# A change to a kernel

A Trainium2 kernel in raw Bass. Each change is traced through the code before it is run; then its result is given, and at the end why.

## The inputs

From the reference program:

~~~python
D_MODEL = 1024
BATCH = 1
SEQ = 512
DEPTH = 1
A_HEADS = 8
A_HEAD_DIM = 64
A_WIDTH = A_HEADS * A_HEAD_DIM
MOBA_BLOCK = 256
MOBA_TOPK = 3
MOBA_QCHUNK = 32
ROPE_THETA = 10000.0
B_HEADS = 4
B_HEAD_DIM = 128
B_WIDTH = B_HEADS * B_HEAD_DIM
MLSTM_CHUNK = 64
CONV_WIDTH = 4
D_FF = ((8 * D_MODEL + 3 * 256 - 1) // (3 * 256)) * 256
NORM_EPS = 1e-6
IN_SIZES = [A_WIDTH, A_WIDTH, A_WIDTH,
            2 * B_WIDTH,
            B_WIDTH, B_WIDTH,
            B_HEADS, B_HEADS,
            D_MODEL, D_MODEL]
IN_WIDTH = sum(IN_SIZES)
IN_SPLITS = [int(s) for s in np.cumsum(IN_SIZES)[:-1]]
CHUNK = 64
QBLK = 128
A_QBLK = CHUNK
HEAD_DIM = 64
A_DIM = A_HEADS * HEAD_DIM
IDX_HEADS = 8
IDX_DIM = 64
TOPK_MAX = 256
B_HEADS_2 = 8
B_DIM = B_HEADS_2 * HEAD_DIM
C_HEADS = 4
C_HEAD_DIM = 128
C_DIM = C_HEADS * C_HEAD_DIM
N_MEM = 256
N_BRANCH = 3
D_FF_2 = ((8 * D_MODEL // 3 + 255) // 256) * 256
REL_BUCKETS = 32
REL_MAX_DIST = 128
EPS = 1e-6
N_IN = sum(SPLIT_SIZES)
def setup_inputs(seed=0):
    out = dict(first_inputs(seed))
    for name, value in second_inputs(seed + 1).items():
        if name != "x":
            out[name + "_2"] = value
    return out
def setup_inputs(seed=0):
    import zlib
    import numpy as np
    out = dict(_drawn_inputs(seed))
    spreads = {}
    factors = {'b_igate': 64.0,
     'mlstm_norm_g': 3.429,
     'b_gate_2': 8.0,
     'g_mem_2': 8.0,
     'g_mix_post_2': 3.449,
     'g_ffn_pre_2': 3.342,
     'g_ffn_post_2': 16.196,
     'rel_bias_2': 4.226}
    for name, (base, spread) in spreads.items():
        noise = np.random.default_rng([zlib.crc32(name.encode()), seed]).standard_normal(out[name].shape)
        drawn = base * np.exp(spread * noise) if base else spread * noise
        out[name] = __import__('jax').numpy.asarray(drawn.astype(out[name].dtype))
    for name, factor in factors.items():
        out[name] = (out[name] * factor).astype(out[name].dtype)
    return out
~~~

## The kernel

This version passes the check below. Parts that the changes do not touch are left out, as marked.

~~~python
from contextlib import ExitStack, contextmanager
from itertools import product
import numpy as np
import concourse.bass as bass
from concourse import mybir
from concourse.alu_op_type import AluOpType as ALU
F32 = mybir.dt.float32
F32R = mybir.dt.float32r
BF16 = mybir.dt.bfloat16
ACT = mybir.ActivationFunctionType
AX = mybir.AxisListType
P = 128
T = 512
QT = T // P
DM = 1024
KT = DM // P
# ... lines 17 to 49 left out
TAB = {}
_c = 0
for _name, _n in [("ident", P), ("ones", P), ("negtri", P), ("negones", P), ("before", P), ("upto", P),
# ... lines 53 to 65 left out
    def step(self, ins):
        self.mark(ins)
        self.eng.wait_ge(self.sem, self.value())
# ... lines 69 to 80 left out
def build(nc, stream, xT, memT, vecs, tabs, relb, outT):
    with ExitStack() as ctx, ExitStack() as work:
# ... lines 83 to 100 left out
        hT = fixed("hT", [P, KT, T], F32)
# ... lines 102 to 115 left out
        ident = kept[:, TAB["ident"]:TAB["ident"] + P]
# ... lines 117 to 159 left out
        y2a_lo = ar("y2a_lo", [P, 4, T], F32R, 32)
        cq = ar("cq", [P, 4, T], F32, 48)
        y2c_hi = ar("y2c_hi", [P, 4, T], F32R, 48)
        y2c_lo = ar("y2c_lo", [P, 4, T], F32R, 56)
        iq = ar("iq", [P, 4, T], F32, 64)
        ik = ar("ik", [P, T], F32, 72)
        iwt = ar("iwt", [NHA, T], F32, 99)
        KEYS = [P * (t + 1) for t in range(QT)]
        WOFF = [0, 0, KEYS[1], KEYS[1] + KEYS[2]]
        score = ar("score", [P, WOFF[3] + KEYS[3]], F32, 74)
        MOFF = [0, KEYS[0], KEYS[0] + KEYS[1], KEYS[0] + KEYS[1] + KEYS[2]]
        pick = ar("pick", [P, MOFF[3] + KEYS[3]], BF16, 80)
        top8 = ar("top8", [P, 8], F32, 78.75)
        bias = ar("bias", [P, NHA, T], F32, 83)
        st = [ar(f"st{i}", [P, T], F32, 64 + 2 * i) for i in range(4)]
        m2_hi = ar("m2_hi", [P, KT, T], F32R, 83)
        m2_lo = ar("m2_lo", [P, KT, T], F32R, 64)
        g2b = ar("g2b", [P, KT, T], F32, 64)
        o2 = ar("o2", [P, KT, T], F32, 0)
        soft = [st[2], st[3], tmp[4], tmp[5]]
        soft_lo = [ar("soft_lo0", [P, T], F32R, 68), ar("soft_lo1", [P, T], F32R, 70),
                   ar("soft_lo2", [P, T], F32R, 99 + 8), ar("soft_lo3", [P, T], F32R, 99 + 10)]
        ex = [st[0], st[1], ar("ex2", [P, T], F32, 74), ar("ex3", [P, T], F32, 76)]
        soft_hi = [ar(f"soft_hi{i}", [P, T], F32R, at_kib) for i, at_kib in enumerate((64, 66, 74, 76))]
        sum_tiles = [[tmp[2], tmp[3]], [at("sum2", [P, T], F32, mk_at), at("sum3", [P, T], F32, mk_at + 2 * K)]]
        def sums(e, n, c0, c1):
            x = sum_tiles[e][n % 2]
            return x[:, c0 - 3 * P:c1 - 3 * P] if n == 0 else x[:, c0:c1]
        sticks = [tmp[0], tmp[1], at("stick2", [P, T], F32, mv_at), at("stick3", [P, T], F32, mv_at + 2 * K)]
        HALF = T // 2
        late_sq = ar("late_sq", [P, 4, HALF], F32, 88)
        t_even = ar("t_even", [P, KT // 2, HALF], F32, 92)
        LATE = [6, 7, 0, 1]
        fw_hi = ar("fw_hi", [P, 3, DM], F32R, 40)
        fw_lo = ar("fw_lo", [P, 3, DM], F32R, 52)
        ffn_sq = ar("ffn_sq", [P, KT, T], F32, 20)
        second_hi = ar("second_hi", [P, KT, T], F32R, 24)
        second_lo = ar("second_lo", [P, KT, T], F32R, 40)
        first_sq = ar("first_sq", [P, T], F32, 24)
        blank = ar("blank", [P, T], BF16, 26)
        first_hi = ar("first_hi", [P, KT, T], F32R, 56)
        first_lo = ar("first_lo", [P, KT, T], F32R, 72)
        VB_BANKS = [0, 1, 6, 7]
        BLANKS = 9
        zero_l = ar("zero_l", [P, P], BF16, 72)
        zero_r = ar("zero_r", [P, T], BF16, 73)
        tab_in = ar("tab_in", [P, 2 * P], F32, 96)
        buckets = ar("buckets", [32, 640], F32, 0)
        relb_in = ar("relb_in", [32, NHA], F32, 3)
        gvals = ar("gvals", [NHA, 640], F32, 4)
        ps = ctx.enter_context(nc.psum_tensor("ps", [P, 8, T], F32))
        def late_out(n, half):
            return ps[:, 2 + n // 2, HALF * (n % 2):HALF * (n % 2) + HALF] if half == 0 else ps[:, LATE[n], HALF:T]
        late_rs = [ps[:, 5, 0:HALF], ps[:, 3, 0:HALF]]
# ... lines 214 to 219 stand in the diff
        landed = [sem(f"landed{s}") for s in range(R)]
        hi_ready = sem("hi_ready")
        lo_ready = sem("lo_ready")
        w_used = sem("w_used")
        bank_free = [sem(f"bank_free{b}") for b in range(8)]
        loads = {n: sem(f"ld_{n}") for n in ("x0", "x1", "x2", "x4", "x6", "w_first", "mem", "vec", "kept", "masks", "rope", "bias_in", "g1", "g2", "bias", "ikdup",
                                          "m_rows", "spread0", "spread1", "turned0", "turned1")}
        dve_step = sem("dve_step")
        act_step = sem("act_step")
        pe_step = sem("pe_step")
        consts = sem("consts")
        nsem = {}
        def named(n):
            if n not in nsem:
                nsem[n] = sem(n)
            return nsem[n]
        out_done = sem("out_done")
        NORMS = ["n_mix", "n_ffn", "n_mem", "n_fin", "n_mix2", "n_post2", "n_ffn2", "n_fpost2"]
        SPLITS = ["n_mix", "n_ffn", "n_mem", "n_mix2", "n_ffn2"]
        SCALED = ["n_mix", "n_mem", "n_mix2"]
        PER_NORM = {"sq": KT, "add": KT - 1, "ms": 1, "rs": 1}
        OTHER_SUMS = {"n_post2": {"sq": 5, "add": 4, "ms": 2, "rs": 2},
                      "n_ffn2": {"sq": 2 * KT, "add": KT - 1, "ms": 1, "rs": 1}}
        def of_norm(name, kind, value):
            if kind in PER_NORM:
                before_it = sum(OTHER_SUMS.get(n, PER_NORM)[kind] for n in NORMS[:NORMS.index(name)])
            else:
                before_it = (SCALED if kind == "u" else SPLITS).index(name) * KT
            return named("norm_" + kind), before_it + value
        def of_attention(name, kind, value):
            steps, outputs = {"moba": (0, 0), "mem": (32, 4), "dsa": (48, 8)}[name]
            return named("attention" + kind), (outputs if kind in ("_y", "_yhi") else steps) + value
        A_STEPS = [(2 * p + e, t) for p in range(NHA // 2) for t in range(QT) for e in range(2)]
        C_STEPS = [(h, t) for h in range(NHB) for t in range(QT)]
        B_STEPS = [(2 * p + e, i) for p in range(NHA // 2) for i in reversed(range(QT)) for e in range(2)]
        BY_VECTOR = FIRST["aq"] + AHEAD, FIRST["aq"] + AHEAD + 8
        I_STEPS = [(t, h) for t in range(1, QT) for h in range(NHA)]
        block = work.enter_context(nc.Block())
        RMS_BANK = 7
        upto_ps = ps[:, 6, 0:P]
        def pair_bank(h):
            return 6 + (h // 2) % 2
        def stick_bank(s):
            return 2 + s % 6
        def index_bank(s):
            return 2 + s % 6
        post_rs = [ps[:, 3, 0:HALF], ps[:, 7, 0:HALF]]
        post_t = [ps[:, 4, 0:HALF], ps[:, 5, 0:HALF]]
        HALF_BANKS = [1, 4, 5, 6, 7, 0]
        half_sq = [ps[:, 3, HALF:T], ps[:, 2, HALF:T]]
        HALVES = [slice(0, HALF), slice(HALF, T)]
        FIRST_FFN2 = [1, 6, 0]
        def ffn2_banks(pair):
            return [(1, 6), (0, 7), (4, 5)][pair]
# ... lines 274 to 288 left out
        def _(sp):
            sp.dma_start(w_raw[:, 0, 0:T], stream[0, :, 0:T]).then_inc(loads["w_first"], 16)
            sp.dma_start(hT[:, 0], xT[:, 0]).then_inc(loads["x0"], 16)
            sp.dma_start(w_raw[:, 0, T:2 * T], stream[0, :, T:2 * T]).then_inc(landed[0], 16)
            sp.dma_start(hT[:, 1], xT[:, 1]).then_inc(loads["x1"], 16)
            sp.dma_start(hT[:, 2:4], xT[:, 2:4]).then_inc(loads["x2"], 16)
            sp.dma_start(w_raw[:, 1], stream[1]).then_inc(landed[1], 16)
            for k in (4, 6):
                sp.dma_start(hT[:, k:k + 2], xT[:, k:k + 2]).then_inc(loads[f"x{k}"], 16)
# ... lines 298 to 317 left out
            for half in range(2):
                cols = slice(HALF * half, HALF * half + HALF)
                for i, k in enumerate(LAST[half]):
                    sp.wait_ge(named("y_odd" if i % 2 else "y_even"), KT // 2 * half + i // 2 + 1)
                    sp.dma_start(outT[:, k, cols], hT[:, k, cols]).then_inc(out_done, 16)
            sp.wait_ge(out_done, 16 * 2 * KT)
        @block.gpsimd
        def _(pool):
# ... lines 326 to 354 left out
            for half in range(2):
                cols = slice(HALF * half, HALF * half + HALF)
                for i, k in enumerate(LAST[half]):
                    if i % 2:
                        continue
                    pool.wait_ge(named("y_scaled"), KT * half + i + 1)
                    pool.tensor_tensor(hT[:, k, cols], hT[:, k, cols], t_even[:, i // 2], ALU.add)\
                        .then_inc(named("y_even"), 1)
        @block.tensor
        def _(pe):
# ... lines 365 to 414 left out
            def token_unit(t, j, banks, xh, xl, midway=None):
                pe.wait_ge(lo_ready, t + 1)
                for k2 in range(2):
                    if midway and k2 == 1:
                        midway()
                    for i, b in enumerate(banks):
# ... lines 421 to 446 left out
            def tiles(name, n, xh, xl, cols=T, ready=None):
                u = FIRST[name]
                if ready:
                    two_units(u, xh, xl, cols, ready)
                for j in range(2 if ready else 0, n):
                    tile_unit(u + j, (u + j) % R, j % 2, xh, xl, cols)
# ... lines 453 to 510 left out
            def softmax_attention(name, steps, head_q, head_k, keys, values, extra, out_of, opens, ready, between,
# ... lines 512 to 518 left out
                for g in range(turns + 2):
# ... lines 520 to 545 left out
                    if g < turns:
                        for e in range(2):
                            adds = extra(steps[2 * g + e][1])
                            for j, (c0, c1, add) in enumerate(adds):
# ... lines 550 to 559 left out
                    if 1 <= g <= turns:
                        if g == 1:
                            settle([4, 5])
                        for e in range(2):
                            s = 2 * (g - 1) + e
                            pe.wait_ge(*of_attention(name, "_pn", s + 1))
                            for kb in range(keys[steps[s][1]] // P):
                                m = pe.transpose(ps[:, 4 + e, kb * P:kb * P + P],
                                                 pr[s % 4][:, kb * P:kb * P + P], ident)
# ... lines 569 to 650 left out
            for j in range(8):
                t = FIRST["qa"] + j
                tile_unit(t, t % R, j % 2, u_hi, u_lo)
                if j == 5:
                    pe.wait_ge(named("rows_done"), 1)
                    acquire(2)
                    for q in range(QT):
                        m = pe.matmul(ps[:, 2, NHB * q:NHB * q + NHB], rows[:, 3, q * P:q * P + P], ident[0:4, 0:4],
# ... lines 659 to 742 left out
            for t in range(QT):
                m = pe.matmul(ps[:, 6, NHA * t:NHA * t + NHA], iwt[:, t * P:t * P + P], ident[0:NHA, 0:NHA],
# ... lines 745 to 836 left out
            with repeat(pe, 4, [(uses[b], 2) for b in range(4)]) as i:
                for j, kind in enumerate("ggaggc"):
# ... lines 839 to 847 left out
            def half_norm(half):
                acquire(2)
                pe.wait_ge(named("post2_add"), 3 * half + 3)
                pe.matmul(ps[:, 2, 0:HALF], ones, tmp[2][:, HALVES[half]], start=True, stop=True)\
                  .then_inc(named("norm_ms"), 1)
            for half, cols in enumerate(HALVES):
                for j in (5, 6, 7):
# ... lines 855 to 857 left out
                    for k in range(KT):
# ... lines 859 to 861 left out
                        m = split_mm(ps[:, b, 0:HALF], w_hi[:, t % R, c], w_lo[:, t % R, c], m2_hi[:, k, cols],
                                     m2_lo[:, k, cols], k == 0, k == KT - 1)
                    m.then_inc(named("out2_a") if half == 0 else w_used, 1)
            def ffn2_part(j, half, ks):
                t, b, cols = FIRST["ffn2"] + j, FIRST_FFN2[j], HALVES[half]
# ... lines 867 to 869 left out
                for k in ks:
                    pe.wait_ge(*of_norm("n_ffn2", "lo", KT * half + k + 1))
                    c = slice(k * P, k * P + P)
                    m = split_mm(ps[:, b, cols], fw_hi[:, j, c], fw_lo[:, j, c], u_hi[:, k, cols],
                                 u_lo[:, k, cols], k == 0, k == KT - 1)
# ... lines 875 to 895 left out
                pe.matmul(ps[:, 2, :], ones, ffn_sq[:, 0], start=True, stop=True).then_inc(named("norm_ms"), 1)
            t = FIRST["ffn2"] + 4
            tile_unit(t, t % R, ffn2_banks(2)[0], u_hi, u_lo, midway=ffn2_norm)
            tiles_loop("ffn2", 44, u_hi, u_lo, None, banks=ffn2_banks, made=5, later=ffn2_banks)
            down("down2a", [2, 3, 4, 5], named("ffn2_a"))
            u = FIRST["down2b"]
            def late_unit(j, slot, a, n, k2, out, x0, x1, start, stop):
                c = slice(k2 * T + n * P, k2 * T + n * P + P)
                w_h, w_l = w_hi[:, slot, c], w_lo[:, slot, c]
                pe.matmul(out, w_h, a(a_hi)[:, x0:x1], start=start, stop=False, skip_group_check=True)
                pe.matmul(out, w_h, a(a_lo)[:, x0:x1], start=False, stop=False, skip_group_check=True)
                return pe.matmul(out, w_l, a(a_hi)[:, x0:x1], start=False, stop=stop, skip_group_check=True)
            def whole(j, t, slot, a_of, first=False):
                pe.wait_ge(lo_ready, t + 1)
                for k2 in range(2):
                    for n in range(4):
                        if first and k2 == 0:
                            acquire(LATE[n])
                        m = late_unit(j, slot, a_of(k2), n, k2, ps[:, LATE[n], :], 0, T, first and k2 == 0, False)
                m.then_inc(w_used, 1)
            def fixed_a(j):
                return lambda k2: lambda x: x[:, 2 * j + k2]
            whole(0, u, u % R, fixed_a(0), first=True)
            with pe.Fori(0, 2) as i:
                for j in range(R):
                    def moving_a(k2, j=j):
                        return lambda x: x[:, bass.ds(i * (2 * R) + (2 * (1 + j) + k2), 1)].rearrange("p a n -> p (a n)")
                    whole(1 + j, i * R + (u + 1 + j), (u + 1 + j) % R, moving_a)
            whole(7, u + 7, (u + 7) % R, fixed_a(7))
            acquire(2)
            acquire(3)
            for j in (8, 9, 10):
                pe.wait_ge(lo_ready, u + j + 1)
                for n, k2 in (sorted(product(range(4), range(2))) if j == 10 else
                              [(n, k2) for k2 in range(2) for n in range(4)]):
                    m = late_unit(j, (u + j) % R, fixed_a(j)(k2), n, k2, late_out(n, 0), 0, HALF,
                                  j == 8 and k2 == 0 and n % 2 == 0, j == 10 and k2 == 1 and n % 2 == 1)
                    if j == 10 and k2 == 1 and n % 2 == 1:
                        m.then_inc(named("late_a"), 1)
            pe.wait_ge(named("late_taken"), 4)
            for j in (8, 9, 10):
                for i, (n, k2) in enumerate(sorted(product(range(4), range(2))) if j == 10 else
                                            [(n, k2) for k2 in range(2) for n in range(4)]):
                    if j == 8 and i == 7:
                        acquire(4)
                        pe.wait_ge(*of_norm("n_fpost2", "add", 7))
                        pe.matmul(ps[:, 4, 0:HALF], ones, tmp[2][:, 0:HALF], start=True, stop=True)\
                          .then_inc(named("norm_ms"), 1)
                        pe.matmul(ps[:, 2, 0:HALF], ones, tmp[2][:, HALF:T], start=True, stop=False)
                    m = late_unit(j, (u + j) % R, fixed_a(j)(k2), n, k2, late_out(n, 1), HALF, T,
                                  False, j == 10 and k2 == 1)
                    if j == 10 and k2 == 1:
                        m.then_inc(named("late_b"), 1)
            pe.wait_ge(*of_norm("n_fpost2", "add", 9))
# ... lines 950 to 955 stand in the diff
            def exponentials():
                act.preload_act_table_set("natural_log_exp_and_others")
            def sigmoids():
                act.preload_act_table_set("sigmoid_and_others")
            def feed(t, slot, turn):
                act.wait_ge(landed[slot], 16 * turn + 16)
                if not (isinstance(t, int) and t < R):
                    act.wait_ge(w_used, t - (R - 1))
                act.activation(w_hi[:, slot], w_raw[:, slot], ACT.Copy).then_inc(hi_ready, 1)
            def feed_after(t):
                if t + AHEAD < UNITS:
                    feed(t + AHEAD, (t + AHEAD) % R, (t + AHEAD) // R)
            def feed_loop(u, j, i, per):
                t = u + j + AHEAD
                feed(i * per + t, t % R, i * (per // R) + t // R)
            def norm_act(name, src, n):
                for k in range(KT):
                    square(name, src, n, k)
                root(name, n)
            def square(name, src, n, k):
                if k == 0:
                    own.step(act.activation(tmp[2][:, 0:n], src(k), ACT.Square))
                    act.sem_inc(named("norm_sq"), 1)
                else:
                    if k >= 3:
                        act.wait_ge(*of_norm(name, "add", k - 2))
                    act.activation(square_at(name, k)[:, 0:n], src(k), ACT.Square).then_inc(named("norm_sq"), 1)
            def root(name, n, b=2, parts=1, dst=None):
                act.wait_ge(*of_norm(name, "ms", parts))
                own.step(act.activation(tmp[3][:, 0:n], ps[:, b, 0:n], ACT.Ln, scale=1.0 / DM, bias=small[:, 8:9]))
                act.sem_inc(bank_free[b], 1)
                act.activation(tmp[3][:, 0:n] if dst is None else dst, tmp[3][:, 0:n], ACT.Exp, scale=-0.5)\
                   .then_inc(named("norm_rs"), 1)
            def raw_hi(name, gain, k):
                act.activation(u_hi[:, k], hT[:, k], ACT.Copy, scale=vec[:, VEC[gain] + k:VEC[gain] + k + 1])\
                   .then_inc(named("norm_hi"), 1)
            def norm_hi(name, dst, n):
                for k in range(KT):
                    norm_hi_tile(name, dst, n, k)
            def norm_hi_tile(name, dst, n, k):
                act.wait_ge(*of_norm(name, "u", k + 1))
                act.activation(dst[:, k], scaled(name, k), ACT.Copy).then_inc(named("norm_hi"), 1)
            def copies(name, n, dst, scale=1.0, fed=0, first=0):
                for j in range(n):
                    t = FIRST[name] + j
                    if j >= fed:
                        feed_after(t)
                    act.wait_ge(w_used, t + 1)
                    b = first + j % 2
                    own.step(act.activation(dst(j), ps[:, b, :], ACT.Copy, scale=scale))
                    act.sem_inc(bank_free[b], 1)
                    act.sem_inc(named(name + "_copied"), 1)
            def token_copies(name, banks, dst):
                for j in range(4):
                    feed_after(FIRST[name] + j)
                act.wait_ge(w_used, FIRST[name] + 4)
                for i, b in enumerate(banks):
                    own.step(act.activation(dst[:, i], ps[:, b, :], ACT.Copy))
# ... lines 1014 to 1035 left out
            def softmax_act(name, steps, keys, biased, opens_after, yhi, between, after_turn=None, pr=probs, prT=probsT):
                turns = len(steps) // 2
                for g in range(turns + 2):
# ... lines 1039 to 1051 left out
                    if 1 <= g <= turns:
                        for e in range(2):
# ... lines 1054 to 1058 left out
                            act.activation(prT[e][:, 0:nk], ps[:, 4 + e, 0:nk], ACT.Copy)\
                               .then_inc(named("attention_pt"), 1)
                    if g >= 2:
                        s = 2 * (g - 2) + 1
                        if opens_after(*steps[s]) is not None:
                            y, b = opens_after(*steps[s])
                            act.wait_ge(*of_attention(name, "_av", s + 1))
                            act.activation(yhi[:, y], ps[:, b, :], ACT.Copy).then_inc(named("attention_yhi"), 1)
# ... lines 1067 to 1072 left out
            def first_raw(k):
                if f"x{k}" in loads:
                    act.wait_ge(loads[f"x{k}"], 16)
                act.activation(first_hi[:, k], hT[:, k], ACT.Copy, scale=vec[:, VEC["mix"] + k:VEC["mix"] + k + 1])\
                   .then_inc(named("first_hi"), 1)
            def first_square(k):
                if k >= 3:
                    act.wait_ge(*of_norm("n_mix", "add", k - 2))
                act.activation(first_square_at(k), hT[:, k], ACT.Square).then_inc(named("norm_sq"), 1)
            rs_col = tmp[5][:, 0:4 * QT]
            def vb_copy(i):
# ... lines 1084 to 1087 left out
                own.step(act.activation(vb[:, i], ps[:, VB_BANKS[i], :], ACT.Copy, scale=rs_col[:, 4 * i:4 * i + 1]))
# ... lines 1089 to 1091 left out
            act.activation(w_hi[:, 0, 0:T], w_raw[:, 0, 0:T], ACT.Copy).then_inc(named("first_w_hi"), 1)
# ... lines 1093 to 1095 left out
            act.activation(w_hi[:, 0, T:2 * T], w_raw[:, 0, T:2 * T], ACT.Copy).then_inc(hi_ready, 1)
# ... lines 1097 to 1099 left out
            act.activation(w_hi[:, 1, 0:T], w_raw[:, 1, 0:T], ACT.Copy).then_inc(named("first_w_hi"), 1)
            act.activation(w_hi[:, 1, T:2 * T], w_raw[:, 1, T:2 * T], ACT.Copy).then_inc(hi_ready, 1)
# ... lines 1102 to 1125 left out
            act.activation(identb[:, :], ident, ACT.Copy).then_inc(consts, 1)
            act.activation(maska[:, :], tab_in[:, 0:P], ACT.Copy).then_inc(consts, 1)
            act.activation(maskb[:, :], tab_in[:, P:2 * P], ACT.Copy).then_inc(consts, 1)
            act.activation(negtri_r[:, :], negtri, ACT.Copy).then_inc(consts, 1)
            t = FIRST["gif"]
            act.wait_ge(w_used, t + 1)
            own.step(act.activation(rows[:, 0, :], ps[0:4, 0, :], ACT.Copy))
            own.step(act.activation(rows[:, 1, :], ps[32:36, 0, :], ACT.Copy))
# ... lines 1134 to 1136 left out
            own.step(act.activation(gvals[:, 0:320], ps[0:NHA, 6, 0:320], ACT.Copy))
            act.sem_inc(bank_free[6], 1)
            own.step(act.activation(gvals[:, 320:640], ps[0:NHA, 7, 0:320], ACT.Copy))
# ... lines 1140 to 1186 left out
            for j in range(8):
# ... lines 1188 to 1194 left out
                own.step(act.activation(tmp[j % 2][:, :], ps[:, j % 2, :], ACT.Copy,
# ... lines 1196 to 1201 left out
                if j == 6:
                    act.wait_ge(named("acol_ps"), 1)
                    own.step(act.activation(acol[:, :], ps[:, 2, 0:QT * NHB], ACT.Copy, scale=-1.0))
                    act.sem_inc(bank_free[2], 1)
                    act.activation(upto_ps, upto, ACT.Copy).then_inc(named("upto_in"), 1)
# ... lines 1207 to 1214 left out
            def head_out(h):
                act.wait_ge(named("ml_y"), h + 1)
                act.activation(yb_hi[:, h], tmp[5][:, :], ACT.Copy).then_inc(named("yb_hi"), 1)
# ... lines 1218 to 1253 left out
            def merge_act():
# ... lines 1255 to 1264 left out
                with repeat(act, 4, [(own, 4), (used, 4)]) as i:
                    for j, kind in enumerate("ggaggc"):
# ... lines 1267 to 1290 left out
            out_act("out1", "n_ffn", lambda k: hT[:, k], "ffn")
# ... lines 1292 to 1330 left out
            down_act("down1a", "n_fin", lambda k: hT[:, k], 0, memory_split)
            down_act("down1b", "n_fin", lambda k: hT[:, k], 1)
            def mk_copy(j):
                act.wait_ge(w_used, FIRST["mk"] + j + 1)
                own.step(act.activation(mk[:, j, :], ps[:, 4 + j, 0:MEM], ACT.Copy))
                act.sem_inc(bank_free[4 + j], 1)
                act.sem_inc(named("mk_copied"), 1)
            def second_raw(k):
                act.wait_ge(named("fin_x"), k + 1)
                act.activation(second_hi[:, k], hT[:, k], ACT.Copy, scale=vec[:, VEC["mix2"] + k:VEC["mix2"] + k + 1])\
# ... lines 1341 to 1346 left out
            for k in range(KT):
                act.wait_ge(named("fin_x"), k + 1)
                square("n_mix2", lambda k: hT[:, k], T, k)
# ... lines 1350 to 1364 left out
            for k in range(KT):
                if k == 2:
                    act.wait_ge(w_used, FIRST["mv"] + 4)
                    feed_after(FIRST["iq"])
                    for i in range(2):
                        own.step(act.activation(mv[:, i], ps[:, 4 + i, :], ACT.Copy))
# ... lines 1371 to 1378 left out
            for j in (2, 3):
# ... lines 1380 to 1382 left out
                own.step(act.activation(iq[:, j, :], ps[:, 2 + j, :], ACT.Copy))
# ... lines 1384 to 1388 left out
            own.step(act.activation(ik[0:64, :], ps[0:64, 0, :], ACT.Copy))
            act.dma_start(ik[64:128, :], ik[0:64, :]).then_inc(loads["ikdup"], 16)
            own.step(act.activation(iwt[:, :], ps[64:64 + NHA, 0, :], ACT.Copy))
# ... lines 1392 to 1396 left out
            own.step(act.activation(iws[:, :], ps[:, 6, 0:QT * NHA], ACT.Copy, scale=IW_SCALE))
            act.sem_inc(bank_free[6], 1)
            act.sem_inc(named("iws_done"), 1)
            def cq_copy(j):
                act.wait_ge(w_used, FIRST["cq"] + j + 1)
                b = (j + 1) % 2
                own.step(act.activation(cq[:, j, :], ps[:, b, :], ACT.Copy, scale=DENSE_SCALE))
                act.sem_inc(bank_free[b], 1)
                act.sem_inc(named("cq_copied"), 1)
            for s, (t, h) in enumerate(I_STEPS):
# ... lines 1407 to 1424 left out
            for g in range(turns + 3):
                if g >= 3:
                    s = 2 * (g - 3)
                    h, i = B_STEPS[s]
                    if i == 0:
                        act.wait_ge(named("sb_av"), s + 2)
                        act.activation(y2b_hi[:, h // 2], ps[:, 1, :], ACT.Copy).then_inc(named("sb_yhi"), 1)
                if g < turns:
# ... lines 1433 to 1439 left out
                    for e in range(2):
# ... lines 1441 to 1443 left out
                        act.activation(soft_hi[s % 4][:, 0:w], soft[s % 4][:, 0:w], ACT.Copy)\
                           .then_inc(named("sb_by_act"), 1)
                        if e == (0 if g % 4 == 3 else 1) and g % 2 == 1:
                            q = g // 2
                            act.wait_ge(w_used, FIRST["aq"] + q + 1)
                            own.step(act.activation((aq if q < 4 else ak)[:, q % 4, :], ps[:, 0, :], ACT.Copy,
# ... lines 1450 to 1478 left out
            def half_root(half):
                act.wait_ge(*of_norm("n_post2", "ms", half + 1))
                x = tmp[3][:, HALVES[half]]
                own.step(act.activation(x, ps[:, 2, 0:HALF], ACT.Ln, scale=1.0 / DM, bias=small[:, 8:9]))
                act.sem_inc(bank_free[2], 1)
                act.activation(post_rs[half], x, ACT.Exp, scale=-0.5).then_inc(named("norm_rs"), 1)
            def ffn2_tile(half, k):
                cols = HALVES[half]
                act.wait_ge(named("post2_x"), KT * half + k + 1)
                act.activation(u_hi[:, k, cols], hT[:, k, cols], ACT.Copy,
                               scale=vec[:, VEC["ffn2"] + k:VEC["ffn2"] + k + 1]).then_inc(named("norm_hi"), 1)
                act.activation(ffn_sq[:, k, cols], hT[:, k, cols], ACT.Square).then_inc(named("norm_sq"), 1)
            def feed_ffn2(j):
                act.wait_ge(landed[(f + j) % R], 16 * ((f + j) // R) + 16)
                act.activation(fw_hi[:, j], w_raw[:, (f + j) % R], ACT.Copy).then_inc(hi_ready, 1)
            def feed_over(j):
                act.wait_ge(landed[(f + j) % R], 16 * ((f + j) // R) + 16)
                act.wait_ge(w_used, f + j - 5)
                act.activation(w_hi[:, (f + j) % R], w_raw[:, (f + j) % R], ACT.Copy).then_inc(hi_ready, 1)
            half_square(0)
            feed_ffn2(0)
            half_square(1)
            feed_ffn2(1)
            feed_ffn2(2)
            half_square(2)
            half_root(0)
            half_square(3)
            for k in range(KT):
                ffn2_tile(0, k)
                if k == 1:
                    feed_over(3)
                    half_square(4)
                if k == 3:
                    half_square(5)
                if k == 5:
                    half_root(1)
            for k in range(KT):
                ffn2_tile(1, k)
            feed_over(4)
            feed_after(f + 3)
            feed_after(f + 4)
            root("n_ffn2", T)
            def two_turns(u, epilogue):
                epilogue(u, 0)
                feed_after(u + 5)
                epilogue(u + 2, 2)
                feed_after(u + 6)
                feed_after(u + 7)
                epilogue(u + 4, 4)
                feed_after(u + 8)
                epilogue(u + 6, 6)
                epilogue(u + 8, 8)
                feed_after(u + 9)
                feed_after(u + 10)
                epilogue(u + 10, 10)
                feed_after(u + 11)
            ffn_act("ffn2", first=two_turns)
            down_act("down2a", "n_fpost2", lambda k: o3[:, k], 0)
            for j in range(11):
                feed_after(FIRST["down2b"] + j)
            act.wait_ge(*of_norm("n_fpost2", "add", 3))
            for n in range(4):
                act.wait_ge(named("n_fpost2_src"), 4 + n + 1)
                if n >= 2:
                    act.wait_ge(*of_norm("n_fpost2", "add", 3 + n - 1))
                act.activation(tmp[n % 2][:, 0:HALF], o3[:, 4 + n, 0:HALF], ACT.Square).then_inc(named("norm_sq"), 1)
            def late_root(half, b):
                act.wait_ge(*of_norm("n_fpost2", "ms", half + 1))
                x = tmp[3][:, HALF * half:HALF * half + HALF]
                own.step(act.activation(x, ps[:, b, 0:HALF], ACT.Ln, scale=1.0 / DM, bias=small[:, 8:9]))
                if half:
                    act.activation(late_rs_sbuf, x, ACT.Exp, scale=-0.5).then_inc(named("norm_rs"), 1)
                act.activation(late_rs[half], x, ACT.Exp, scale=-0.5).then_inc(named("norm_rs"), 1)
            late_root(0, 4)
            for n in range(4):
# ... lines 1554 to 1559 stand in the diff
            step = own.step
            def v(name, k):
                return vec[:, VEC[name] + k:VEC[name] + k + 1]
            def add_square(name, n, k):
                dve.wait_ge(*of_norm(name, "sq", k + 1))
                if k == 0:
                    return
                if k >= 2:
                    dve.wait_ge(*of_norm(name, "add", k - 1))
                dve.tensor_tensor(tmp[2][:, 0:n], square_at(name, k)[:, 0:n], tmp[2][:, 0:n], ALU.add)\
                   .then_inc(named("norm_add"), 1)
            def norm_split(name, gain, src, n, hi, lo, memory_from=None):
                dve.wait_ge(*of_norm(name, "rs", 1))
                def low(k):
                    if k == memory_from:
                        dve.wait_ge(w_used, FIRST["mv"] + 4)
                    dve.wait_ge(*of_norm(name, "hi", k + 1))
                    dve.tensor_tensor(lo[:, k], scaled(name, k), hi[:, k].bitcast(F32), ALU.subtract)\
                       .then_inc(named("norm_lo"), 1)
                depth, rs = (4, tmp[3][:, 0:n]) if name == "n_mem" else (2, norm_rs)
                for k in range(KT):
                    if k >= depth:
                        dve.wait_ge(*of_norm(name, "lo", k - depth + 1))
                    dve.scalar_tensor_tensor(out=scaled(name, k), in0=src(k), scalar=v(gain, k),
                                             in1=rs, op0=ALU.mult, op1=ALU.mult)\
                       .then_inc(named("norm_u"), 1)
                    if k >= 1:
                        low(k - 1)
                low(KT - 1)
                dve.wait_ge(*of_norm(name, "lo", KT))
            def raw_low(name, gain, k):
                dve.wait_ge(*of_norm(name, "hi", k + 1))
                dve.scalar_tensor_tensor(out=u_lo[:, k], in0=hT[:, k], scalar=v(gain, k), in1=u_hi[:, k].bitcast(F32),
                                         op0=ALU.mult, op1=ALU.subtract).then_inc(named("norm_lo"), 1)
            def filled(name, k, kept_at, off=0):
                dve.wait_ge(w_used, FIRST[name] + k + 1)
                step(dve.tensor_copy(kept_at(k), ps[:, (k + off) % 2, :]))
                dve.sem_inc(bank_free[(k + off) % 2], 1)
                dve.sem_inc(named(name + "_copied"), 1)
            def softmax_dve(name, steps, keys, biased, opens_after, yhi, ylo, between, kept_at, off=0,
                            after_turn=None, pr=probs):
                turns = len(steps) // 2
                for g in range(turns + 3):
                    if g < turns:
                        for e in range(2):
                            i = 2 * g + e
                            h, t = steps[i]
                            nk = keys[t]
                            c = i % 4
                            src = ps[:, 2 + e, 0:nk]
                            nb = small[:, c:c + 1]
                            dve.wait_ge(*of_attention(name, "_s", i + 1))
                            if i >= 4:
                                dve.wait_ge(*of_attention(name, "_t", i - 3))
# ... lines 1614 to 1646 left out
            def first_low(k):
                dve.wait_ge(named("first_hi"), k + 1)
                dve.scalar_tensor_tensor(out=first_lo[:, k], in0=hT[:, k], scalar=v("mix", k),
# ... lines 1650 to 1684 left out
            norm_split("n_mix", "mix", lambda k: hT[:, k], T, u_hi, u_lo)
# ... lines 1686 to 1845 left out
            for j in range(KT):
                dve.wait_ge(w_used, FIRST["out1"] + j + 1)
                b = out_banks(j // 2)[j % 2]
                step(dve.tensor_tensor(hT[:, j], ps[:, b, :], hT[:, j], ALU.add))
# ... lines 1850 to 1856 left out
            def ffn_dve(name, gain, banks_of=ffn_banks, later=lambda pair: (0, 1)):
                u, per = FIRST[name], 2 * R
                made = Tally(dve, named(name + "_e"))
                dve.wait_ge(*of_norm("n_" + gain, "rs", 1))
# ... lines 1861 to 1893 left out
            for half, (name, banks) in enumerate((("down1a", [2, 3, 4, 5]), ("down1b", [6, 7, 0, 1]))):
                for n, b in enumerate(banks):
                    k = 4 * half + n
                    down_ready(name, n)
                    step(dve.tensor_tensor(hT[:, k], ps[:, b, :], hT[:, k], ALU.add))
# ... lines 1899 to 1903 left out
            dve.wait_ge(*of_norm("n_fin", "rs", 1))
            for k in range(KT):
                dve.scalar_tensor_tensor(out=hT[:, k], in0=hT[:, k], scalar=v("fin", k), in1=norm_rs,
# ... lines 1907 to 1915 left out
            for k in range(KT):
# ... lines 1917 to 1919 left out
                dve.scalar_tensor_tensor(out=second_lo[:, k], in0=hT[:, k], scalar=v("mix2", k),
# ... lines 1921 to 1923 left out
            norm_split("n_mix2", "mix2", lambda k: hT[:, k], T, u_hi, u_lo, KT // 2)
# ... lines 1925 to 1931 left out
            for s, (t, h) in enumerate(I_STEPS):
# ... lines 1933 to 2018 left out
            def half_copy(i):
# ... lines 2020 to 2023 left out
                step(dve.tensor_copy(o2[:, 5 + i % 3, HALVES[i // 3]], ps[:, HALF_BANKS[i], 0:HALF]))
# ... lines 2025 to 2041 left out
            def post_added(half, k):
                dve.wait_ge(named("post2_x_scaled"), KT * half + k + 1)
                x = hT[:, k, HALVES[half]]
                dve.tensor_tensor(x, post_t[k % 2], x, ALU.add).then_inc(named("post2_x"), 1)
            def ffn2_low(half, k):
                cols = HALVES[half]
                dve.wait_ge(*of_norm("n_ffn2", "hi", KT * half + k + 1))
                dve.scalar_tensor_tensor(out=u_lo[:, k, cols], in0=hT[:, k, cols], scalar=v("ffn2", k),
                                         in1=u_hi[:, k, cols].bitcast(F32), op0=ALU.mult, op1=ALU.subtract)\
# ... lines 2051 to 2059 left out
            for n in range(2 * KT + 2):
                if n % KT == 0 and n < 2 * KT:
                    dve.wait_ge(*of_norm("n_post2", "rs", n // KT + 1))
# ... lines 2063 to 2068 left out
                if n == 3:
                    half_copy(4)
                    half_add(3)
                if n == 4:
                    half_copy(5)
                    half_add(4)
                if n == 5:
                    half_add(5)
            t = FIRST["ffn2"] + 3
            dve.wait_ge(lo_ready, t)
            dve.wait_ge(hi_ready, t + 1)
            dve.tensor_tensor(w_lo[:, t % R], w_raw[:, t % R], w_hi[:, t % R].bitcast(F32), ALU.subtract)\
               .then_inc(lo_ready, 1)
            for k in range(1, KT):
                dve.wait_ge(*of_norm("n_ffn2", "sq", KT + k + 1))
                if k >= 2:
                    dve.wait_ge(*of_norm("n_ffn2", "add", k - 1))
                dve.tensor_tensor(ffn_sq[:, 0], ffn_sq[:, 0], ffn_sq[:, k], ALU.add).then_inc(named("norm_add"), 1)
            ffn_dve("ffn2", "ffn2", ffn2_banks, ffn2_banks)
            for k in range(4):
                down_ready("down2a", k)
                step(dve.tensor_copy(o3[:, k], ps[:, 2 + k, :]))
                dve.sem_inc(bank_free[2 + k], 1)
                dve.sem_inc(named("n_fpost2_src"), 1)
                if k >= 1:
                    add_square("n_fpost2", T, k - 1)
            add_square("n_fpost2", T, 3)
            dve.wait_ge(w_used, FIRST["down2b"] + 8)
            for n in range(4):
                dve.tensor_copy(o3[:, 4 + n, 0:HALF], ps[:, LATE[n], 0:HALF]).then_inc(named("late_taken"), 1)
            def late_add(n):
                dve.wait_ge(*of_norm("n_fpost2", "sq", 4 + n + 1))
                dve.wait_ge(*of_norm("n_fpost2", "add", 3 + n))
                dve.tensor_tensor(tmp[2][:, 0:HALF], tmp[2][:, 0:HALF], tmp[n % 2][:, 0:HALF], ALU.add)\
                   .then_inc(named("norm_add"), 1)
            dve.wait_ge(named("late_taken"), 4)
            for n in range(4):
                dve.wait_ge(named("late_a"), 1 + n // 2)
                x = o3[:, 4 + n, 0:HALF]
                dve.tensor_tensor(x, late_out(n, 0), x, ALU.add).then_inc(named("n_fpost2_src"), 1)
                if n >= 1:
                    late_add(n - 1)
            late_add(3)
            for half in range(2):
                cols = slice(HALF * half, HALF * half + HALF)
                dve.wait_ge(*of_norm("n_fpost2", "rs", half + 1))
                for i in range(KT + 1):
                    if i < KT:
                        k = LAST[half][i]
                        if half and k == 0:
                            dve.wait_ge(*of_norm("n_fpost2", "rs", 3))
                        o = late_out(k - 4, 1) if half and k >= 4 else o3[:, k, cols]
                        rs = late_rs_sbuf if half and k >= 4 else late_rs[half]
                        if i % 2 == 0:
# ... lines 2123 to 2139 stand in the diff
                        if n == 2:
                            dve.wait_ge(*of_norm("n_fpost2", "add", 8))
                        dve.tensor_tensor(late_sq[:, 0], late_sq[:, 0], late_sq[:, n], ALU.add)\
                           .then_inc(named("norm_add"), 1)
def k_tiles(w):
    n = w.shape[1] // P
    return w.reshape(KT, P, n, P).transpose(2, 1, 0, 3).reshape(n, P, DM)
def k_pairs(w):
    return w.reshape(-1, 2, P, T).transpose(0, 2, 1, 3).reshape(-1, P, DM)
def up_tiles(w):
    return w.reshape(4, P, 4, 2, P).transpose(2, 1, 3, 0, 4).reshape(4, P, DM)
def by_partition(x):
    return x.reshape(-1, P).T
def turns_of(gates, ups):
    parts = []
    for j in range(4):
        for g, up in zip(gates, ups):
            parts += [g[2 * j:2 * j + 2], up[j:j + 1]]
    return parts
def weight_stream(a):
    w1, w2 = a["w_in"][0], a["w_in_2"][0]
    kv, gu, gu2 = a["w_mem_kv_2"][0], a["w_gate_up"][0], a["w_ffn_in_2"][0]
    def cols(w, c, n):
        return w[:, c:c + n]
    def padded(*pieces):
        out, at = [], 0
        for start, piece in pieces:
            out += [np.zeros((DM, start - at), np.float32), piece]
            at = start + piece.shape[1]
        return np.concatenate(out + [np.zeros((DM, P - at), np.float32)], 1)
    def ffn(w):
        both = np.stack([k_tiles(w[:, :FF]), k_tiles(w[:, FF:])], 1)
        return both.reshape(2 * FT, P, DM)
    s = {
        "mk": [k_tiles(cols(kv, 0, 512))], "mv": [k_pairs(cols(kv, 512, 512))],
        "gif": [k_tiles(padded((0, cols(w1, 3584, 4)), (32, cols(w1, 3588, 4))))],
        "qkb": [k_tiles(cols(w1, 1536, 1024))], "vb": [k_pairs(cols(w1, 2560, 512))],
        "ob": [k_tiles(cols(w1, 3072, 512))], "va": [k_pairs(cols(w1, 1024, 512))],
        "qa": [k_tiles(cols(w1, 0, 512))], "ka": [k_tiles(cols(w1, 512, 512))],
        "gate1a": [k_tiles(cols(w1, 3592, DM))], "gate1b": [k_tiles(cols(w1, 3592 + DM, DM))],
        "up1": [x[j:j + 1] for j in range(4) for x in (up_tiles(a["w_proj_b"][0]), up_tiles(a["w_proj_a"][0]))],
        "out1": [k_tiles(a["w_out"][0])], "ffn1": [ffn(gu)],
        "down1a": [k_pairs(a["w_down"][0][:, :512])], "down1b": [k_pairs(a["w_down"][0][:, 512:])],
        "iq": [k_tiles(cols(w2, 1536, 512))], "ikw": [k_tiles(padded((0, cols(w2, 2048, 72))))],
        "cq": [k_tiles(cols(w2, 3656, 512))], "bv": [k_pairs(cols(w2, 3144, 512))],
        "bq": [k_tiles(cols(w2, 2120, 512))], "bk": [k_tiles(cols(w2, 2632, 512))],
        "av": [k_pairs(cols(w2, 1024, 512))], "aq": [k_tiles(cols(w2, 0, 512))],
        "ak": [k_tiles(cols(w2, 512, 512))],
        "gate2b": [k_tiles(cols(w2, 4168 + DM, DM))], "up2b": [up_tiles(a["w_up_b_2"][0])],
        "merge2": turns_of([k_tiles(cols(w2, 4168 + DM * b, DM)) for b in (0, 2)],
                           [up_tiles(a[f"w_up_{b}_2"][0]) for b in "ac"]),
        "out2": [k_tiles(a["w_out_2"][0])], "ffn2": [ffn(gu2)],
        "down2a": [k_pairs(a["w_ffn_out_2"][0][:, :512])], "down2b": [k_pairs(a["w_ffn_out_2"][0][:, 512:])],
# ... lines 2193 to 2211 left out
def tables():
# ... lines 2213 to 2216 left out
    put("ident", i == j)
# ... lines 2218 to 2231 left out
    half = DA // 2
# ... lines 2233 to 2265 left out
~~~

## The check

Each version is built for the chip and then run in the instruction-level simulator with its race detector on. The run must end, and the outputs must be finite and agree with the reference within bounds. A version can fail by a data race, a semaphore race, a deadlock, NaN or inf, wrong values, a read of memory that it has not written, or a refusal by the build. The simulator fills memory that was never written with NaN and refuses most reads of bytes that still belong to an earlier tile. The race detector takes semaphore waits and drains, with what follows from them, as order. Queue order serves between TensorE's matmuls and transposes, except in the row-tile case below; on another engine it does not order a compute instruction's write after an earlier compute instruction's read, whatever the distance. It also counts as data races, when nothing orders them, two engines on one PSUM bank and 32-partition quadrant, reads included; two matmuls from different row tiles of one tiling mode into one bank and quadrant; and two Pool instructions in which different Q7 cores both read or both write the same 16 partitions, the cores being counted from each operand's start partition. A wait on an engine's compute instruction covers its earlier compute instructions. Most reads of SBUF or PSUM bytes last written under another tensor's name are refused, padding included.

## Change 1, to the kernel above

~~~diff
--- before.py
+++ after.py
@@ -214,6 +214,7 @@
         late_rs_sbuf = tmp[5][:, 0:HALF]
         LAST = [[0, 1, 2, 3, 4, 5, 6, 7], [4, 5, 6, 7, 0, 1, 2, 3]]
         t_odd = [ps[:, 4, HALF:T], ps[:, 5, HALF:T]]
+        BY_PE = [(1, 4), (3, 2)]
         g_one = nc.dram_tensor("g_one", [NHA * 640], F32, kind="Internal").ap()
         g_rep = nc.dram_tensor("g_rep", [P * NHA * 640], F32, kind="Internal").ap()
         m_rows = nc.dram_tensor("m_rows", [NHB * 2 * T], F32, kind="Internal").ap()
@@ -950,6 +951,17 @@
             pe.matmul(ps[:, 2, 0:HALF], ones, late_sq[:, 0], start=False, stop=False)
             pe.wait_ge(*of_norm("n_fpost2", "sq", 12))
             pe.matmul(ps[:, 2, 0:HALF], ones, late_sq[:, 3], start=False, stop=True).then_inc(named("norm_ms"), 1)
+            for n, (i, b) in enumerate(BY_PE):
+                if n == 0:
+                    pe.wait_ge(*of_norm("n_fpost2", "rs", 1))
+                    pe.wait_ge(named("y_odd"), KT // 2 - 1)
+                else:
+                    pe.wait_ge(*of_norm("n_fpost2", "rs", 2))
+                pe.matmul(ps[:, b, 0:HALF], ident, hT[:, LAST[1][i], HALF:T], start=True, stop=False)
+            for i, b in BY_PE:
+                pe.wait_ge(named("y_scaled"), KT + i + 1)
+                pe.matmul(ps[:, b, 0:HALF], ident, late_sq[:, i // 2], start=False, stop=True)\
+                  .then_inc(named("late_b"), 1)
         @block.scalar
         def _(act):
             own = Tally(act, act_step)
@@ -1554,6 +1566,9 @@
                 act.wait_ge(named("late_b"), n + 1)
                 act.activation(late_sq[:, n], late_out(n, 1), ACT.Square).then_inc(named("norm_sq"), 1)
             late_root(1, 2)
+            for n, (i, b) in enumerate(BY_PE):
+                act.wait_ge(named("late_b"), 4 + n + 1)
+                act.activation(hT[:, LAST[1][i], HALF:T], ps[:, b, 0:HALF], ACT.Copy).then_inc(named("y_odd"), 1)
         @block.vector
         def _(dve):
             own = Tally(dve, dve_step)
@@ -2123,17 +2138,26 @@
                             t = t_even[:, i // 2]
                             if half:
                                 dve.wait_ge(named("y_even"), i // 2 + 1)
+                        elif half and i in (1, 3):
+                            t = late_sq[:, i // 2]
                         else:
                             t = t_odd[i // 2 % 2]
-                            if KT // 2 * half + i // 2 >= 2:
+                            if half:
+                                dve.wait_ge(named("y_odd"), i // 2 + 1)
+                            elif i // 2 >= 2:
                                 dve.wait_ge(named("y_odd"), KT // 2 * half + i // 2 - 1)
                         dve.scalar_tensor_tensor(out=t, in0=o, scalar=v("fpost2", k), in1=rs,
                                                  op0=ALU.mult, op1=ALU.mult).then_inc(named("y_scaled"), 1)
-                    if i >= 2 and i % 2 == 0:
+                    if i >= (6 if half else 2) and i % 2 == 0:
                         k = LAST[half][i - 1]
                         dve.wait_ge(named("y_scaled"), KT * half + i)
-                        dve.tensor_tensor(hT[:, k, cols], t_odd[(i - 1) // 2 % 2], hT[:, k, cols], ALU.add)\
-                           .then_inc(named("y_odd"), 1)
+                        y = dve.tensor_tensor(hT[:, k, cols], t_odd[(i - 1) // 2 % 2], hT[:, k, cols], ALU.add)
+                        if half and i == 6:
+                            dve.wait_ge(named("y_odd"), KT // 2 + 2)
+                            step(y)
+                            dve.sem_inc(named("y_odd"), 1)
+                        else:
+                            y.then_inc(named("y_odd"), 1)
                 if half == 0:
                     for n in (1, 2):
                         dve.wait_ge(*of_norm("n_fpost2", "sq", 8 + n + 1))
~~~

### Trace

1. The hunks in order.
 - Hunk 1 adds `BY_PE = [(1, 4), (3, 2)]`: positions 1 and 3 of `LAST[1]` (k = 5 and 7), PSUM banks 4 and 2.
 - Hunk 2 (TensorE) adds four fp32 matmuls into `ps[:, b, 0:HALF]`, reading `ident`, `hT[:, 5 or 7, HALF:T]` and `late_sq[:, 0 or 1]`. They wait on `norm_rs`, `y_odd` and `y_scaled`, and increment `late_b` twice more.
 - Hunk 3 (ScalarE) adds two copies from those banks to `hT`, each incrementing `y_odd`.
 - Hunk 4 (VectorE) sends the products at half 1, i = 1 and 3, to `late_sq[:, 0]` and `late_sq[:, 1]`. It changes the `y_odd` wait before the other `t_odd` writes, drops the adds at half 1, i = 2 and 4, and adds an ordered `sem_inc` at i = 6.

2. Index check. `LAST[1] = [4,5,6,7,0,1,2,3]`, so i = 1 is k = 5 and i = 3 is k = 7. TensorE and ScalarE take `LAST[1][i]`, and VectorE writes `late_sq[:, i // 2]`, which is 0 and 1. The product and the old `hT` are summed through `ident`. The first matmul has start=True over 256 columns and the second has start=False over the same ones, so the has_written bits make it add. Between them comes the bank 2 start, which clears only bank 2's bits. The values are right on paper.

3. Operand legality. `ident`, `hT` and `late_sq` are F32 in SBUF, the output is 256 fp32 columns inside one 2 KiB bank, and ScalarE reads PSUM and writes SBUF. Nothing here gives the build cause to refuse.

4. `y_odd` counts. Half 0 adds at i = 2, 4, 6, 8 give 1 to 4 on VectorE. ScalarE then gives 5 and 6. VectorE at half 1, i = 6 gives 7 and at i = 8 gives 8. SP's waits for half 1 are 4 + 0 + 1 = 5 (k=5), 6 (k=7), 7 (k=1) and 8 (k=3), which matches.
 Could ScalarE's increment overtake VectorE's fourth? ScalarE waits `late_b` >= 5, whose matmul waits `y_scaled` >= 4·2 + 1 + 1 = 10. The tenth `y_scaled` is VectorE's half 1, i = 1 product, issued after the half 0, i = 8 add, and a wait on an engine's compute instruction covers its earlier compute instructions. So 4 precedes 5.
 Could 7 overtake 6? `dve.wait_ge(named("y_odd"), KT // 2 + 2)` is 6 and stands before the `sem_inc`. `step(y)` also waits for the add itself. The count to 8 is sound.

5. `late_b` and `y_scaled`. `late_b` reaches 4 from the earlier matmuls, then 5 and 6 from TensorE in order, and ScalarE waits on 5 then 6. `y_scaled` is incremented once per product, so `KT + i + 1` is 10 for i = 1 and 12 for i = 3, exactly the products of k = 5 and 7. No deadlock shows: VectorE's wait for 6 sits at i = 6, while TensorE needs only products 10 and 12, both earlier. ScalarE reaches the copies after `late_root(1, 2)`, which needs the `norm_ms` increment placed before the new TensorE loop.

6. Reuse of `late_sq`. Slot 0 was read by TensorE's norm matmul and written by VectorE sums. Half 1 begins after `rs` >= 2, from `late_root(1, 2)`, which waits on the `norm_ms` after those matmuls. So the writes at i = 1 and 3 come after the old readers.

7. Bank 2. ScalarE's Ln reads bank 2 in `late_root(1, 2)`. TensorE waits `rs` >= 2 before its new start matmul there, which covers that Ln. VectorE's `late_out(0,0)` and `late_out(1,0)` reads of bank 2 precede the norm work. No later VectorE access names bank 2: `late_rs[1]` is bank 3, `t_odd` is banks 4 and 5, and `late_out(n, 1)` is banks 6, 7, 0, 1. Bank 2 closes.

8. Bank 4 before the new matmul. `late_root(0, 4)` reads bank 4 and is covered by `rs` >= 1. VectorE uses `t_odd[0] = ps[:, 4, HALF:T]` in half 0: written at i = 1 and i = 5, read by the adds at i = 2 and i = 6, the first and third `y_odd`. TensorE waits `KT // 2 - 1` = 3, so every half 0 use of bank 4 is finished.

9. Bank 4 after the new matmul. Does half 1 use `t_odd[0]` again? The branch `elif half and i in (1, 3)` diverts i = 1 and 3 only. At i = 5, `t_odd[i // 2 % 2]` is `t_odd[2 % 2]`, i.e. `ps[:, 4, HALF:T]`, and the scalar_tensor_tensor writes it. At i = 6 the tensor_tensor reads it. At i = 7, `t_odd[1]` is bank 5.
 The wait at i = 5 is `dve.wait_ge(named("y_odd"), i // 2 + 1)`, i.e. 3. That is the half 0, i = 6 add. It protects the old contents of `t_odd[0]` but says nothing of TensorE's bank 4 matmuls or ScalarE's bank 4 copy, whose increment is the fifth. The removed expression gave 4 + 2 - 1 = 5 here, which would now have named ScalarE's copy.

10. Does another chain order VectorE's i = 5 after that use? VectorE's waits in half 1 up to there are these.
 - `rs` >= 2 at entry.
 - `y_even` >= 1, 2, 3 at i = 0, 2, 4, all half 0 Pool adds.
 - `rs` >= 3 at k = 0 (i = 4).
 `rs` 3 is the last activation of `late_root(1, 2)`, issued before ScalarE's copies, so it covers neither copy. It depends on the `norm_ms` increment, which precedes TensorE's first bank 4 matmul. The wait for 6 at i = 6 comes after the tensor_tensor `y` in the queue, so it holds neither the i = 6 read nor the i = 5 write.
 In the other direction, TensorE's last `y_scaled` wait is 12, while i = 5 is product 14. ScalarE waits on `late_b` only. So neither direction is ordered.

11. Do different columns excuse it? TensorE writes columns 0:HALF and VectorE writes HALF:T, both over 128 partitions. The Trainium skill's page on PSUM says two different engines on one bank and quadrant collide even at disjoint columns. The check counts the same, reads included. The conflicting pairs in bank 4 are VectorE's write at i = 5 and read at i = 6 against TensorE's two matmuls and ScalarE's copy.

12. Remaining places. At i = 7 the wait for 4 covers both half 0 reads of `t_odd[1]`, and bank 5 has no new user. `hT[:, 5, HALF:T]` is read by TensorE before ScalarE overwrites it, ordered by `late_b`, and SP's output DMA waits for that copy. These close.

13. Weighing. Counts, values and waits for completion hold, and the run should not hang. The one fault is bank 4: the half 1, i = 5 product and i = 6 add are unordered with the new TensorE and ScalarE accesses. The missing order does not depend on timing, so a detector that works by semaphore order should report it. The forecast is a data race by PSUM bank conflict.

Verdict before the run: it fails with a data race (chance of passing: 4 in 100).

### Result

The version failed with a data race.

~~~text
PsumBankConflict: PSUM bank conflict (core 0): DVE WRITE(ps) and the earlier PE WRITE(ps) both use PSUM bank 4, partitions 0-31, and nothing orders them: the earlier instruction is PE instruction #7668 and engine DVE is only synchronized with PE instructions through #7667.
Prior Instruction I-7034 :  PE Matmult wait:S[y_odd]>=3 out=[dt.float32@ps_set+2048:[[4096, 128], [1, 256]]] in=[dt.float32@hT_56_set+2816:[[4096, 128], [1, 256]], dt.float32@kept_59_set:[[768, 128], [1, 128]]] start_tensor_calc=True stop_tensor_calc=False tile_size=(128, 128) tile_position=(0, 0) 
Current Instruction I-13099 : DVE TensorScalarPtr wait:S[y_odd]>=3 out=[dt.float32@ps_set+2304:[[4096, 128], [1, 256]]] in=[dt.float32@o3_53_set+768:[[4096, 128], [1, 256]], dt.float32@vec_63_set+57:[[126, 128], [1, 1]], dt.float32@ps_set+1536:[[4096, 128], [1, 256]]] op0=AluOpType.mult reverse0=False op1=AluOpType.mult reverse1=False apply_transpose=False is_tensor_scalar_addr=False is_scalar_tensor_tensor=True is_tensor_tensor_scan=False negate_second_output=False  update:S[y_scaled]++1
~~~

## Trying a fix

Step 9 found this fault: I-13099 is the half 1, i = 5 product into `t_odd[0]`, waiting `y_odd` >= 3, and I-7034 is the start matmul in bank 4. The wait must be for 5, ScalarE's bank 4 copy, which also covers both matmuls.

~~~diff
--- before.py
+++ after.py
@@ -2144,5 +2144,5 @@
                             t = t_odd[i // 2 % 2]
                             if half:
-                                dve.wait_ge(named("y_odd"), i // 2 + 1)
+                                dve.wait_ge(named("y_odd"), KT // 2 + i // 2 - 1)
                             elif i // 2 >= 2:
                                 dve.wait_ge(named("y_odd"), KT // 2 * half + i // 2 - 1)
~~~

The wait becomes 5 at i = 5 and 6 at i = 7. Five names the bank 4 copy, which follows both its matmuls, and also covers the third half 0 add. The copy needs only products 10 and 12 at most and `rs` 2, all earlier, so no cycle forms. Six is already awaited at i = 6. The i = 6 read follows too. What remains is a fault elsewhere that the first report hid, which the recounted banks make unlikely. Chance of passing: 91 in 100.

The patched version passed the check.

The run confirms that with `KT // 2 + i // 2 - 1` no race is reported; the patched version was not run on a chip. The patch cures the fault. It puts the i = 5 product after both bank 4 matmuls and the copy, which is the order that was missing. The wait for 6 at i = 7 adds no order, as i = 6 already waits for it. "The wait must be for 5" holds only while that product stays in bank 4 and means at least 5: 6 would serve, and so would a free bank.

## Why change 1 failed

Before the change no TensorE or ScalarE access to bank 4 followed `late_root(0, 4)`, and `rs` 1 covered that one. The deciding rule is the check's, and the Trainium skill's PSUM page states it for the chip too: two engines on one bank and quadrant at the same time raise an error even at disjoint columns. A chip run can be harmed if the accesses overlap; whether they do was not run.

The trace in hindsight. The forecast was right. Steps 9 and 10 decided it, and both hold: step 9 saw that i = 5 maps back to bank 4 and that the removed expression gave 5 there, the value the patch restores; step 10 showed that no other wait reaches the new accesses. The message names VectorE's write against the opening matmul. The pairs in step 11 with the closing matmul, with ScalarE's copy and with the i = 6 read are likely as well, but no message names them. The patched version supports the closings on the `y_odd` counts, `late_sq` reuse and bank 2, since it keeps those lines and passes. No second fault showed. Step 3 took the dtype of `ident` from a left-out line, the one that makes `kept`; the message shows it as float32.

To carry over. When a change gives a PSUM bank to another engine, evaluate the rotating index of every other use of that bank, other columns included, and check that a wait, or a chain of waits, orders each use in a shared quadrant against the new user and not just against the old contents.
